# A change to a kernel

A Trainium2 kernel in raw Bass. Each change is traced through the code before it is run; then its result is given, and at the end why.

## The inputs

From the reference program:

~~~python
D_MODEL = 1024
BATCH = 1
SEQ = 1024
DEPTH = 1
DEC_BATCH = 8
DEC_SEQ = 1
PAST_LEN = 8192
PAGE_SIZE = 128
D_MIX = D_MODEL
D_HGRN = D_MIX // 2
D_S5 = D_MIX - D_HGRN
HGRN_HEAD_DIM = 128
HGRN_HEADS = D_HGRN // HGRN_HEAD_DIM
HGRN_CHUNK = 64
S5_GROUP_CH = 16
S5_GROUPS = D_S5 // S5_GROUP_CH
S5_STATE = 64
D_FF = ((8 * D_MODEL // 3 + 127) // 128) * 128
CONV_W = 3
D_IN_PROJ = 4 * D_HGRN + D_S5
ALPHA = (2 * DEPTH) ** 0.25
BETA = (8 * DEPTH) ** -0.25
LN_EPS = 1e-5
RMS_EPS = 1e-6
F_FLOOR = 1e-20
kernel_name = "hymba_hgrn2_s5_convffn_deepnorm_step"
~~~

The reference program's inputs, by name, type and shape:

~~~text
x_prompt: float32 [1, 1024, 1024]
x_sample: float32 [8, 1, 1024]
state_hgrn: float32 [1, 8, 4, 128, 128]
state_s5_re: float32 [1, 8, 32, 64]
state_s5_im: float32 [1, 8, 32, 64]
cache_ffn_conv: float32 [1, 8, 2, 5632]
w_in: float32 [1, 1024, 2560]
hgrn_lb_logits: float32 [1, 512]
hgrn_norm_g: float32 [1, 128]
s5_lambda_re: float32 [1, 32, 64]
s5_lambda_im: float32 [1, 32, 64]
s5_log_dt: float32 [1, 32]
s5_b_re: float32 [1, 32, 64, 16]
s5_b_im: float32 [1, 32, 64, 16]
s5_c_re: float32 [1, 32, 16, 64]
s5_c_im: float32 [1, 32, 16, 64]
s5_d: float32 [1, 512]
w_glu: float32 [1, 512, 512]
w_out: float32 [1, 1024, 1024]
ln1_g: float32 [1, 1024]
ln1_b: float32 [1, 1024]
w_ffn_up: float32 [1, 1024, 5632]
ffn_conv_w: float32 [1, 3, 5632]
ffn_conv_b: float32 [1, 5632]
w_ffn_down: float32 [1, 2816, 1024]
ln2_g: float32 [1, 1024]
ln2_b: float32 [1, 1024]
~~~

## The kernel

This version passes the check below. Parts that the changes do not touch are left out, as marked.

~~~python
import concourse.bass as bass
from concourse import mybir
from contextlib import ExitStack
F32 = mybir.dt.float32
F32R = mybir.dt.float32r
ALU = mybir.AluOpType
ACT = mybir.ActivationFunctionType
P = 128
D = 1024
KD = D // P
TP = 1024
NS = 8
T = TP + NS
NB = 3
CW = T // NB
# ... lines 16 to 20 left out
G = 32
# ... lines 22 to 32 left out
PARTS = [(0, 4), (4, 4), (8, 4), (12, 4), (16, 6)]
NK = max(n for _, n in PARTS[:-1])
# ... lines 35 to 40 left out
PI_SAFE = 3.1415925
# ... lines 42 to 44 left out
LAST = [(m, b) for m in range(2) for b in range(NB)] + [(m, b) for b in range(NB) for m in range(2, KD)]
HELD = 2 * NB
ACT_LEVEL = 6
HB = CH // 2
# ... lines 49 to 54 stand in the diff
def unit_of(kind, h):
    return F_N + 3 * h + kind
DIRECT = (14, 15)
def rows_of(n):
# ... lines 59 to 87 left out
        last = len(rows_of(n)) - 1
# ... lines 89 to 112 left out
        elif step in ("a+", "b+"):
# ... lines 114 to 118 left out
        elif step in ("kt", "kv", "o"):
            o.append((step, h - 1))
        elif step in ("f0", "f1", "f2"):
# ... lines 122 to 157 left out
        elif step in ("zh", "zl"):
# ... lines 159 to 239 left out
        elif s[0] in parts:
# ... lines 241 to 261 left out
    for q, (j0, nk) in enumerate(PARTS[1:]):
# ... lines 263 to 303 left out
    before, user = {}, {}
# ... lines 305 to 313 left out
class Lane:
    def __init__(self, eng, own):
        self.eng, self.own, self.count, self.last = eng, own, {}, None
    def __call__(self, ins, event=None, by=1):
        if isinstance(event, tuple):
            ins.then_inc(event[0], by)
            self.last = event
            return event
        sem = self.own if event is None else event
# ... lines 323 to 325 left out
        self.last = (sem, self.count[key])
        return self.last
    def sync(self, token=None):
        token = token or self.last
        if token:
            self.eng.wait_ge(*token)
def layer(nc, xT, w_units, w_v, w_glu, w_out, w_up, w_dn, s5q, s5p, dskip, lbl, normg, lnp, convp, s0, cache_old,
          yT, hp, s5st, cache_new, hs, cache_row0):
    ctx = ExitStack()
    with ctx:
        def sb(name, shape, dt=F32, c=ctx):
            return c.enter_context(nc.sbuf_tensor(name, shape, dt))
        def sem(name):
            return ctx.enter_context(nc.semaphore(name))
# ... lines 340 to 348 left out
        ones_ln = sb("ones_ln", [P, P])
        eps_rms, eps_ln = sb("eps_rms", [P, 1]), sb("eps_ln", [P, 1])
        lb, oml, lbt = sb("lb", [P, HEADS]), sb("oml", [P, HEADS]), sb("lbt", [P, 3, HEADS])
        ng, ln_sb = sb("ng", [P, 1]), sb("ln_sb", [P, 4, KD])
        psum = ctx.enter_context(nc.psum_tensor("psum", [P, 8, 512], F32))
# ... lines 354 to 363 left out
        lam = sb("lam", [P, 3, G // 2], F32, pa)
# ... lines 365 to 378 left out
        sm = sb("sm", [P, 28, G // 2], F32, pa)
# ... lines 380 to 411 left out
        R = sb("R", [P, KD, T])
# ... lines 413 to 419 left out
        AH, AL = sb("AH", [P, NK, T], F32R), sb("AL", [P, NK, T], F32R)
        TH = sb("TH", [P, 4, KH, QW], F32R)
        RS = sb("RS", [P, T])
        sqacc = RS[:, 0:2 * CW].rearrange("p (i n) -> p i n", i=2)
# ... lines 424 to 429 left out
        hb = [sb(f"hb{i}", [P, T]) for i in range(2)]
# ... lines 431 to 438 left out
        def sems(names):
            return (sem(x) for x in names.split())
        def two(name):
            return [sem(f"{name}{i}") for i in range(2)]
        loaded = two("loaded")
        hi_done, lo_done = sems("hi_done lo_done")
        mm_done = sem("mm_done")
# ... lines 446 to 452 stand in the diff
        x_hi, x_lo = sems("x_hi x_lo")
# ... lines 454 to 460 stand in the diff
        sf_ready, sq_ready, rms_e, o_full, o_out = sems("sf_ready sq_ready rms_e o_full o_out")
        vs_out, vb_in, sn_ready = sems("vs_out vb_in sn_ready")
        dg_used = sem("dg_used")
        ab_rows_in = [sem(f"ab_rows_in{i}") for i in range(HEADS)]
        g_hi, g_lo = sems("g_hi g_lo")
        z_ready, z_hi, z_lo, m_hi, m_lo = sems("z_ready z_hi z_lo m_hi m_lo")
        stage_in = [sem(f"stage_in{m}") for m in range(KD - 2)]
        wo_hi, wo_lo, out_done, out_evac = sems("wo_hi wo_lo out_done out_evac")
        acc1, mean1, xc1, sq1, sq1_low, sq_high = sems("acc1 mean1 xc1 sq1 sq1_low sq_high")
        sq1_all, sq2_all = sems("sq1_all sq2_all")
        var1, rstd1, t1, x1_hi, x1_lo, y_out = sems("var1 rstd1 t1 x1_hi x1_lo y_out")
        last_done, last_evac = sems("last_done last_evac")
# ... lines 473 to 478 stand in the diff
        w_hi, c_lo, w_lo, w_sum = sems("w_hi c_lo w_lo w_sum")
        tile_done, group_done, down_done, piece, mix = sems("tile_done group_done down_done piece mix")
        h_full = two("h_full")
        rs_out = [sem(f"rs_out{i}") for i in range(4)]
        down_evac = sem("down_evac")
        r_saved = two("r_saved")
        t_sum, t_hi, t_lo = sems("t_sum t_hi t_lo")
        block = ctx.enter_context(nc.Block())
        def banks(slot):
            return psum[:, 3 * slot:3 * slot + 3, 0:CW]
# ... lines 489 to 511 left out
        def blk(b):
            return slice(CW * b, CW * b + CW)
        def evacuated_last(m, b):
            return last_evac, LAST.index((m, b)) + 1
        def square(n):
# ... lines 517 to 522 stand in the diff
            i = int(x[2]) - 1
            return raw[int(x[1]) - 1][:, HW * i:HW * i + HW]
        def in_raw(n):
            return loaded[n % 2], 16 * (n // 2 + 1)
# ... lines 527 to 533 left out
        def staged(m):
            return (RS[:, :], ub[0][:, 2:2 + T], ub[1][:, 2:2 + T], hb[1][:, :])[STAGE[m]]
# ... lines 536 to 579 left out
        def _(sp):
# ... lines 581 to 584 left out
            def load_x(k):
                if k >= X_BUFS:
                    sp.wait_ge(x_lo, k - X_BUFS + 1)
                sp.dma_start(xb[k % X_BUFS], xT[k]).then_inc(row_in[k], 16)
# ... lines 589 to 592 left out
            def load_u(c):
                sp.wait_ge(st_out[c % 3], 16 * (c // 3 + 1))
                if c == 0:
                    sp.wait_ge(consts, 1)
# ... lines 597 to 609 left out
            sp.dma_start(lam[:, :, :].rearrange("p f n -> p (f n)"), s5q).then_inc(lam_in, 16)
            for k in range(3, X_BUFS):
                load_x(k)
            for src, dst in ((lbl, lbt[:, 0, :]), (normg, ng[:, :]), (lnp, ln_sb[:, :, :])):
                sp.dma_start(dst, src).then_inc(small_in, 16)
            sp.wait_ge(dconsts, 2)
            for r in range(PR):
                sp.dma_start(dk[32 * r:32 * r + 16, :, :], dskip.rearrange("j (c r q) -> r j c q", r=PR, q=2)[r]).then_inc(small_in, 16)
# ... lines 618 to 623 left out
            for k in range(KD):
                if k == X_BUFS:
                    sp.wait_ge(x_lo, KD)
                sp.dma_start(V[:, k, :], w_v[k]).then_inc(row_in[k], 16)
            sp.dma_start(XS[:, :, :], xT[:, :, TP:T].rearrange("k p n -> p k n")).then_inc(xs_in, 16)
            sp.dma_start(cache_row0, cache_old[:, 1, :]).then_inc(y_out, 16)
            for step in ORDER:
# ... lines 631 to 642 left out
                elif kind == "s5_d" and step[2] == 0:
                    sp.wait_ge(k_ready, 2 * (c + 1))
# ... lines 645 to 713 left out
                elif kind == "res_load":
# ... lines 715 to 717 left out
                    for m in range(KD):
                        sp.dma_start(R[:, m, :], xT[m]).then_inc(row_in[m], 16)
# ... lines 720 to 730 left out
            def weights_in(w):
# ... lines 732 to 736 left out
                else:
                    j0, nk = PARTS[j]
# ... lines 739 to 772 left out
            for b0, b1 in ((0, 2), (2, NB)):
                sp.wait_ge(x1_hi, KD * b1)
                for m in range(KD):
                    sp.dma_start(rscr[m][:, CW * b0:CW * b1], R[:, m, CW * b0:CW * b1]).then_inc(r_saved[b0 // 2], 16)
            for (kind, j), before, nxt in zip(STAGES[1:], STAGES, STAGES[2:] + [None]):
# ... lines 778 to 810 left out
                else:
# ... lines 812 to 815 left out
                    sp.wait_ge(group_done, group_count(JT - 1, GROUPS[-1][0]))
                    for m in range(KD):
                        if m >= 4:
                            weights_in(("last", j, m))
# ... lines 820 to 830 stand in the diff
            sp.wait_ge(hp_saved, 16 * HEADS)
            sp.wait_ge(hs_saved, 16 * HEADS)
            for s in range(2):
                sp.wait_ge(cache_out[s], 16 * JT)
        @block.scalar
        def _(act):
# ... lines 837 to 840 left out
            def split_hi(n, count, slot, width):
# ... lines 842 to 844 left out
                me(act.activation(wh[slot][:, 0:width], raw[slot][:, 0:width], ACT.Copy), hi_done)
            def out_hi(m):
                act.wait_ge(stage_in[m - 2], 16)
                act.wait_ge(*freed(("kv", HEADS - 1, 1)))
                me(act.activation(WOH[m - 2][:, :], WOR[m - 2][:, :], ACT.Copy), wo_hi)
            for k in range(KD):
                act.wait_ge(row_in[k], 16)
                me(act.activation(XH[:, k, :], xb[k % X_BUFS], ACT.Copy), x_hi)
                if k == 0:
                    act.wait_ge(w0_in, 16)
                    me(act.activation(wh[0][:, half_w[0]], raw[0][:, half_w[0]], ACT.Copy), w0_hi)
                if k == 1:
                    act.wait_ge(loaded[0], 16)
# ... lines 858 to 865 stand in the diff
                return psum[:, 6 + b, :], (free[b], k + 1)
            for step in ORDER:
                kind, c = step[0], step[1]
                if kind == "unit":
# ... lines 870 to 873 left out
                    if c < GLU_N:
# ... lines 875 to 886 left out
                        if c < F_N:
                            for b in range(NB):
                                nn = min(CW, TP - b * CW) // L
                                me(act.activation(dst[:, 0:TP].rearrange("p (t n) -> p n t", t=L)[:, 43 * b:43 * b + nn, :],
                                                  psum[:, 3 * s + b, 0:nn * L].rearrange("p (n t) -> p n t", t=L), ACT.Copy))
                            me(act.activation(dst[:, TP:T], psum[:, 3 * s + 2, CW - NS:CW], ACT.Copy), evacuated(c))
# ... lines 893 to 895 left out
                        else:
                            me(act.activation(b3(dst), banks(s), ACT.Copy), evacuated(c))
# ... lines 898 to 966 left out
                elif kind == "o":
# ... lines 968 to 973 left out
                    me(act.activation(O[:, TP:T], ps[:, 0:NS], ACT.Copy), fr)
                    me.sync()
                    for b in range(NB):
                        me(act.activation(KTQ[:, blk(b)], O[:, blk(b)], ACT.Square), sq_ready)
                    exp_and_ln()
                    held["exp_and_ln"] = True
                elif kind == "ms":
# ... lines 981 to 985 left out
                    me(act.activation(KTQ[:, blk(b)], ps[:, 0:CW], ACT.Ln, bias=eps_rms[:, :]), fr)
                    me.sync()
                    me(act.activation(KTQ[:, blk(b)], KTQ[:, blk(b)], ACT.Exp, scale=-0.5), rms_e)
                elif kind == "gelu":
# ... lines 990 to 992 left out
                    me(act.activation(XH[:, c, 0:TP].rearrange("p (n t) -> p n t", t=L), ys[c][:, NS:NS + NL, :], ACT.Copy))
                    me(act.activation(XH[:, c, TP:T], ys[c][:, 0:NS, 0], ACT.Copy), g_hi)
                elif kind == "mix":
                    act.wait_ge(mm_done, OUT_N)
                    if c < HEADS - 1:
                        act.wait_ge(ab_rows_in[c], 16 * (GC + 1))
                        me(act.activation(XH[:, c, :], zb[c], ACT.Copy), m_hi)
                    else:
                        b = step[2]
                        act.wait_ge(o_full, NB * c + b + 1)
                        me(act.activation(XH[:, c, blk(b)], O[:, blk(b)], ACT.Copy), m_hi)
                elif kind == "wv":
                    for k in range(KD):
                        act.wait_ge(row_in[k], 32)
# ... lines 1007 to 1018 stand in the diff
            def hi(w):
                kind, j, x = w
                for u in BEFORE[w]:
                    if u == ("tile", 0, 0) or u == ("tile", 0, 1):
# ... lines 1023 to 1039 left out
                act.activation(dst, src, ACT.Copy).then_inc(w_hi, 1)
            def layer_norm1():
# ... lines 1042 to 1044 left out
                for b in range(NB):
                    for m in range(KD):
                        act.wait_ge(xc1, KD * b + m + 1)
                        n = KD * b + m - SQ_SLOTS
                        if n >= 0:
                            act.wait_ge(*square_used(n))
                        me(act.activation(square(KD * b + m), R[:, m, blk(b)], ACT.Square), sq1)
# ... lines 1052 to 1068 left out
            def evacuate_tile(j, s):
# ... lines 1070 to 1079 left out
                act.activation(b3(ub[s][:, 2:2 + T]), banks(s), ACT.Copy).then_inc(u_full, 1)
                act.activation(b3(hb[s][:, :]), banks(s), ACT.Identity, scale=cp[s][:, 2:3], bias=cp[s][:, 3:4]).then_inc(h_full[s], 1)
            def take(j, name, group, s, b, bank):
                act.wait_ge(group_done, group_count(j, group))
                act.wait_ge(conv_done, 2 * (j - 1) + s + 1)
                act.activation(ubq(s, b), psum[:, bank, 0:QW], ACT.Copy).then_inc(piece, 1)
            def tap(j, s):
# ... lines 1087 to 1094 left out
                act.activation(hb[s][:, :], ub[s][:, 2:2 + T], ACT.Identity, scale=cp[s][:, 2:3], bias=cp[s][:, 3:4]).then_inc(h_full[s], 1)
            def silu(j):
                act.wait_ge(conv_done, 2 * j + 2)
                act.activation(hb[1][:, :], hb[1][:, :], ACT.Silu).then_inc(silu_done, 1)
            def gated_hi(j):
# ... lines 1100 to 1103 left out
                act.activation(gated("H", j - PARTS[q][0]), a_row(j), ACT.Copy).then_inc(a_hi, 1)
            def high(x):
                act.wait_ge(t_sum, T_SUMS.index(x) + 1)
                if x[:2] in ("T1", "T4"):
                    act.wait_ge(tile_done, 2 * (PLAIN - 1))
                act.activation(t_high(x), t_sums(x), ACT.Copy).then_inc(t_hi, 1)
            for s in range(2):
                evacuate_tile(0, s)
            for (kind, j), before, nxt in zip(STAGES[1:], STAGES, STAGES[2:] + [None]):
# ... lines 1113 to 1195 left out
                else:
                    act.wait_ge(group_done, group_count(JT - 1, GROUPS[-1][0]))
                    gated_hi(held_row)
                    for m in range(2, KD):
# ... lines 1200 to 1203 left out
                        n = PARTS[j][1] * P
                        act.activation(XH[:, m, 0:n], raw[m % 2][:, 0:n], ACT.Copy).then_inc(w_hi, 1)
            exp_and_ln()
            for s in range(2):
# ... lines 1208 to 1241 stand in the diff
            def split_lo(n, slot, width):
                pool.wait_ge(hi_done, n + 1)
                me(pool.tensor_tensor(wl[slot][:, 0:width], raw[slot][:, 0:width], wh[slot][:, 0:width].bitcast(F32), ALU.subtract), lo_done)
            me(pool.memset(ident[:, :], 0.0))
            me.sync()
            me(pool.affine_select(out=ident[:, :], in_=ident[:, :], compare_op=ALU.not_equal, fill=1.0, base=0,
# ... lines 1248 to 1254 left out
            me(pool.affine_select(out=wide_masks[:, 0, :], in_=wide_masks[:, 0, :], compare_op=ALU.not_equal, fill=1.0, base=0,
                                  pattern=[[-1, P]], channel_multiplier=1))
            for l, hh in enumerate(LEVELS[:ACT_LEVEL - 1]):
# ... lines 1258 to 1260 left out
                me(pool.affine_select(out=v, in_=v, compare_op=ALU.is_ge, fill=0.0, base=0,
                                      pattern=[[-2 * hh, P // (2 * hh)], [0, hh]], channel_multiplier=1))
                me.sync()
                me(pool.affine_select(out=v, in_=v, compare_op=ALU.is_ge, fill=0.0, base=hh - 1,
                                      pattern=[[2 * hh, P // (2 * hh)], [0, hh]], channel_multiplier=-1),
                   consts if l == ACT_LEVEL - 2 else None)
# ... lines 1267 to 1279 left out
            def add_squares_x1(b, m):
# ... lines 1281 to 1284 left out
                pool.tensor_tensor(a, square(KD * b) if m == 1 else a, square(KD * b + m), ALU.add).then_inc(sq1_low, 1)
            for b in range(NB):
                acc = hb[1][:, blk(b)]
                top = KD - 1 if b < NB - 1 else KD - 2
                for m in range(1, top + 1):
# ... lines 1290 to 1295 left out
                    summed = me(pool.tensor_tensor(acc, R[:, 0, blk(b)] if m == 1 else acc, R[:, m, blk(b)], ALU.add),
                                acc1 if m == top else None)
                    if b and m == 2:
# ... lines 1299 to 1301 left out
                        pool.wait_ge(sq_high, 2 * b)
                        pool.tensor_tensor(sqacc[:, 0, :], sqacc[:, 0, :], sqacc[:, 1, :], ALU.add).then_inc(sq1_all, 1)
            for k in range(1, 5):
                add_squares_x1(NB - 1, k)
            def lo(w):
# ... lines 1307 to 1314 left out
                pool.tensor_tensor(dst, src, high.bitcast(F32), ALU.subtract).then_inc(w_lo, 1)
# ... lines 1316 to 1322 left out
            def add_squares(b, m):
                pool.wait_ge(sq2, KD * b + m + 1)
                a = sqacc[:, 0, :]
                if m == 1 and b:
                    pool.wait_ge(var2, b)
                pool.tensor_tensor(a, square(KD * b) if m == 1 else a, square(KD * b + m), ALU.add).then_inc(sq_used, 1)
# ... lines 1329 to 1335 stand in the diff
                        me.sync(summed)
                    summed = me(pool.tensor_tensor(acc, R[:, 0, blk(b)] if m == 1 else acc, R[:, m, blk(b)], ALU.add),
                                racc2 if m == top else None)
                    if b and m == 3 - b:
                        for k in range(1, 5):
# ... lines 1341 to 1346 stand in the diff
                w_h, w_l = wh[slot][:, k * P:(k + 1) * P], wl[slot][:, k * P:(k + 1) * P]
                for p_, (w, x) in enumerate(((w_h, xh), (w_h, xl), (w_l, xh))):
                    ins = nc.tensor.matmul(psum[:, 3 * slot + b, 0:CW], w, x[:, k, blk(b)],
                                           start=(first and p_ == 0), stop=(last and p_ == 2))
                return ins
            def products(slot, k, xh, xl, first, last, needs=((), (), ())):
                w_h, w_l = wh[slot][:, k * P:(k + 1) * P], wl[slot][:, k * P:(k + 1) * P]
                for p_, (w, x) in enumerate(((w_h, xh), (w_h, xl), (w_l, xh))):
                    for event in needs[p_]:
                        pe.wait_ge(*event)
                    for b in range(NB):
                        ins = nc.tensor.matmul(psum[:, 3 * slot + b, 0:CW], w, x[:, k, CW * b:CW * b + CW],
                                               start=(first and p_ == 0), stop=(last and p_ == 2))
                return ins
            class Use:
                def __init__(self, name):
# ... lines 1363 to 1365 left out
                    self.ps = psum[:, 6 + self.b, :]
                def done(self, ins):
                    ins.then_inc(fill[self.b], 1)
            def out_rows(i, rows):
                m, b = OUTS[i]
                for k in rows:
                    w_h, w_l = (w[m - 2][:, k * P:(k + 1) * P] for w in (WOH, WOL))
                    for p_, (w, x) in enumerate(((w_h, XH), (w_h, XL), (w_l, XH))):
                        last = nc.tensor.matmul(psum[:, out_bank(i), 0:CW], w, x[:, k, blk(b)],
# ... lines 1375 to 1379 left out
            pe.wait_ge(dconsts, 1)
            for i in range(WARM):
                nc.tensor.matmul(psum[:, 5, 0:P], ones_rms[:, :], ones_ln[:, :], start=True, stop=True)
            for step in ORDER:
# ... lines 1384 to 1414 left out
                elif kind == "values":
# ... lines 1416 to 1419 left out
                    for k in range(KD):
                        if c == NC:
                            pe.wait_ge(row_in[k], 32)
# ... lines 1423 to 1431 left out
                elif kind == "s5_k":
                    pe.wait_ge(ca_ready, c + 1)
# ... lines 1434 to 1443 left out
                elif kind == "s5_w":
                    pe.wait_ge(wb_ready, c + 1)
# ... lines 1446 to 1572 left out
            def mean_x1(b):
# ... lines 1574 to 1576 left out
                if b < NB - 1:
                    nc.tensor.matmul(psum[:, 6, 0:CW], ones_ln[:, :], hb[1][:, blk(b)], start=True, stop=True).then_inc(mean1, 1)
# ... lines 1579 to 1581 left out
                nc.tensor.matmul(psum[:, 6, 0:CW], ones_ln[:, :], R[:, KD - 1, blk(b)], start=False, stop=True).then_inc(mean1, 1)
            def variance_x1(b):
                if b < NB - 1:
# ... lines 1585 to 1587 left out
                    nc.tensor.matmul(psum[:, 7, 0:CW], ones_ln[:, :], sqacc[:, 0, :], start=True, stop=True).then_inc(var1, 1)
# ... lines 1589 to 1592 left out
                pe.wait_ge(sq_high, 2 * (b + 1))
                nc.tensor.matmul(psum[:, 7, 0:CW], ones_ln[:, :], sqacc[:, 1, :], start=False, stop=True).then_inc(var1, 1)
# ... lines 1595 to 1654 left out
            def up_pair(j, before):
                e = j - PLAIN
                for name, combo in GROUPS:
# ... lines 1658 to 1688 left out
                    if e == 0 and product_of in ("P4", "P5", "P6", "P7"):
                        x = {"P4": "T4", "P5": "T1", "P6": "T2", "P7": "T3"}[product_of] + name[2]
                        pe.wait_ge(t_lo, T_PARTS.index(x) + 1)
# ... lines 1692 to 1698 left out
            def down(q, before):
                j0, nk = PARTS[q]
                for m in range(KD):
                    pe.wait_ge(*low_done(("down", q, m)))
                    if m == 0:
                        pe.wait_ge(a_lo, j0 + nk)
# ... lines 1705 to 1709 left out
                    for k in range(nk):
                        for b in range(NB):
                            last = three(3 * (m % 2) + b, (wh[m % 4], wl[m % 4]), k, AH[:, k, blk(b)], AL[:, k, blk(b)], k == 0, k == nk - 1)
# ... lines 1713 to 1720 left out
            q, (j0, nk) = len(PARTS) - 1, PARTS[-1]
            def group(i, ks):
                m, b = LAST[i]
                bank = LAST_BANKS[i % HELD]
                for k in ks:
                    r = slice(k * P, (k + 1) * P)
                    w_h, w_l = (wh[m][:, r], wl[m][:, r]) if m < 2 else (XH[:, m, r], XL[:, m, r])
                    for p_, (w, x) in enumerate(((w_h, "H"), (w_h, "L"), (w_l, "H"))):
                        last = nc.tensor.matmul(psum[:, bank, 0:CW], w, gated(x, k)[:, blk(b)],
                                                start=(k == 0 and p_ == 0), stop=(k == nk - 1 and p_ == 2))
                if k == nk - 1:
                    last.then_inc(last_done, 1)
            def mean(b):
# ... lines 1734 to 1740 stand in the diff
                pe.wait_ge(*evacuated_last(KD - 1, b))
                nc.tensor.matmul(psum[:, 6, 0:CW], ones_ln[:, :], R[:, KD - 1, blk(b)], start=False, stop=True).then_inc(mean2, 1)
            def variance(b):
                pe.wait_ge(sq2_all, b + 1)
                if b:
                    pe.wait_ge(rstd2, b)
                nc.tensor.matmul(psum[:, 7, 0:CW], ones_ln[:, :], sqacc[:, 0, :], start=True, stop=True).then_inc(var2, 1)
            for i in range(HELD):
# ... lines 1749 to 1756 left out
                group(i, range(NK))
            for k in range(NK, nk):
                pe.wait_ge(a_lo, j0 + k + 1)
                for i in range(HELD):
                    group(i, [k])
            for i in range(HELD, len(LAST)):
                m, b = LAST[i]
# ... lines 1764 to 1785 stand in the diff
            me = Lane(dve, dve_own)
            TT, TS, STT = dve.tensor_tensor, dve.tensor_scalar, dve.scalar_tensor_tensor
            def use(name):
                b, k = USES[name]
                dve.wait_ge(fill[b], k + 1)
                return psum[:, 6 + b, :], (free[b], k + 1)
            me(dve.memset(ones_rms[:, :], 1.0 / P))
            me(dve.memset(ones_ln[:, :], 1.0 / D), dconsts)
            me(dve.memset(eps_rms[:, :], RMS_EPS))
            me(dve.memset(dk[:, :, :], 0.0))
            me(dve.memset(psum[:, 6:8, 0:P], 0.0))
            me(dve.memset(eps_ln[:, :], LN_EPS), dconsts)
            def do(ins, event=None):
                me(ins, event)
                me.sync()
            def S(i):
                return sm[:, i, :]
            def powers(A, top):
                m, n = 1, A.shape[2]
                while m < top:
                    w = min(m, top - m)
                    src = A[:, :, :, 1:1 + w]
                    f = [A[:, i, :, m:m + 1].unsqueeze(1).to_broadcast([P, 2, n, w]) for i in range(2)]
                    u_ = [x[:, 0:2 * n * w].rearrange("p (i r n) -> p i r n", i=2, r=n) for x in (ta5, tb5)]
                    me(TT(u_[0], src, f[0], ALU.mult))
                    do(TT(u_[1], src, f[1], ALU.mult))
                    me(TT(A[:, 0, :, m + 1:m + 1 + w], u_[0][:, 0], u_[1][:, 1], ALU.subtract))
# ... lines 1813 to 1823 stand in the diff
                do(STT(S(9), S(10), -TWO_PI_2, S(9), ALU.mult, ALU.add))
                do(STT(S(9), S(10), -TWO_PI_3, S(9), ALU.mult, ALU.add))
                me(TS(S(4), S(9), PI_SAFE, -PI_SAFE, ALU.min, ALU.max))
# ... lines 1827 to 1835 stand in the diff
                me(dve.memset(PW[:, 0, :, 0], 1.0))
                me(dve.memset(PW[:, 1, :, 0], 0.0))
                me(dve.memset(E[:, 0, :, 0], 1.0))
                me(dve.memset(E[:, 1, :, 0], 0.0))
                me(TT(S(14), S(8), S(8), ALU.mult))
                do(TT(S(15), lim, lim, ALU.mult))
                ar, ai = PW[:, 0, :, 1], PW[:, 1, :, 1]
                me(TS(S(13), ar, -1.0, None, ALU.add))
                do(TT(S(14), S(14), S(15), ALU.add))
                me(dve.reciprocal(S(14), S(14)))
                me(TT(S(15), S(13), S(8), ALU.mult))
                me(TT(S(16), ai, lim, ALU.mult))
                me(TT(S(17), ai, S(8), ALU.mult))
                do(TT(S(18), S(13), lim, ALU.mult))
                me(TT(S(15), S(15), S(16), ALU.add))
                do(TT(S(17), S(17), S(18), ALU.subtract))
                me(TT(S(5), S(17), S(14), ALU.mult))
                do(TT(S(4), S(15), S(14), ALU.mult))
                x, y = cos, sin
                for i in range(3):
                    ox, oy = S(19 + 2 * i), S(20 + 2 * i)
                    me(TT(S(25), x, x, ALU.mult))
                    me(TT(S(26), y, y, ALU.mult))
                    do(TT(S(27), x, y, ALU.mult))
                    me(TT(ox, S(25), S(26), ALU.subtract))
                    do(TS(oy, S(27), 2.0, None, ALU.mult))
                    x, y = ox, oy
                powers(PW[:, :, :, :], L)
            def split(dst, src, hi):
                return TT(dst, src, hi.bitcast(F32), ALU.subtract)
            for k in range(KD):
# ... lines 1867 to 1869 left out
                    dve.wait_ge(w0_hi, 1)
                    me(split(wl[0][:, half_w[0]], raw[0][:, half_w[0]], wh[0][:, half_w[0]]), w0_lo)
                if 1 <= k <= 2:
                    dve.wait_ge(hi_done, k)
# ... lines 1874 to 1881 stand in the diff
            me.sync()
            me(TT(lb[:, :], lbt[:, 2, :], lbt[:, 2, :], ALU.subtract))
            me.sync()
            me(TS(oml[:, :], lb[:, :], -1.0, 1.0, ALU.mult, ALU.add))
            def s5_prep(c):
# ... lines 1887 to 1892 left out
                for i, (x, y) in enumerate(((bre, bim), (bim, bre))):
                    me(TT(t0[i], x, bc(S(4)), ALU.mult))
                    me(TT(t1[i], y, bc(S(5)), ALU.mult))
# ... lines 1896 to 1898 left out
                me(TT(bb[0][:, :, :], t0[0], t1[0], ALU.subtract))
                do(TT(bb[1][:, :, :], t0[1], t1[1], ALU.add))
# ... lines 1901 to 1904 left out
                do(TT(u1, bj(cim), bt(PWv[:, 1]), ALU.mult))
                do(TT(CA[0][:, :, :, :], u0, u1, ALU.subtract))
                me(TT(u0, bj(cre), bt(PWv[:, 1]), ALU.mult))
                do(TT(u1, bj(cim), bt(PWv[:, 0]), ALU.mult))
                do(STT(CA[1][:, :, :, :].rearrange("p r t j -> p (r t j)"), ta5[:, 0:PR * (L + 1) * 16], -1.0,
                       tb5[:, 0:PR * (L + 1) * 16], ALU.mult, ALU.subtract), ca_ready)
# ... lines 1911 to 1913 left out
                if c == 0:
                    dve.wait_ge(consts, 1)
# ... lines 1916 to 2079 left out
            for step in ORDER:
# ... lines 2081 to 2100 left out
                elif kind == "level":
                    if first_level:
                        dve.wait_ge(consts, 2)
# ... lines 2104 to 2135 left out
                elif kind == "unit" and c >= OUT_N:
                    m = c - OUT_N
                    dve.wait_ge(mm_done, c + 1)
                    dve.wait_ge(row_in[m], 48)
                    me(STT(b3(R[:, m, :]), b3(R[:, m, :]), ALPHA, banks(c % 2), ALU.mult, ALU.add), evacuated(c))
            def evacuate(i):
                m, b = OUTS[i]
                dve.wait_ge(out_done, i + 1)
                dve.wait_ge(row_in[m], 48)
# ... lines 2145 to 2150 left out
            def add_squares(b):
                a = sqacc[:, 1, :]
                for m in (6, 7):
                    dve.wait_ge(sq1, KD * b + m + 1)
                    if m > 6:
                        dve.wait_ge(sq_high, 2 * b + 1)
# ... lines 2157 to 2193 left out
            def low(x):
                dve.wait_ge(t_hi, T_PARTS.index(x) + 1)
                dve.tensor_tensor(t_low(x), t_sums(x), t_high(x).bitcast(F32), ALU.subtract).then_inc(t_lo, 1)
# ... lines 2197 to 2228 left out
            def low_up(j, x):
# ... lines 2230 to 2232 left out
                TT(half(wl, i), src, half(wh, i).bitcast(F32), ALU.subtract).then_inc(c_lo, 1)
            def gated_lo(j):
                dve.wait_ge(a_hi, j + 1)
                k = j - PARTS[part_of(j)][0]
                TT(gated("L", k), a_row(j), gated("H", k).bitcast(F32), ALU.subtract).then_inc(a_lo, 1)
            def conv(j, s):
# ... lines 2239 to 2243 left out
                STT(h_[:, TP:T], w[:, 12:20], w[:, 1:2], h_[:, TP:T], ALU.mult, ALU.add).then_inc(h0_ready, 1)
                dve.wait_ge(h0_ready, 2 * j + s + 1)
                STT(h_[:, 0:TP], u_[:, 0:TP], w[:, 0:1], h_[:, 0:TP], ALU.mult, ALU.add)
                STT(h_[:, TP:T], w[:, 4:12], w[:, 0:1], h_[:, TP:T], ALU.mult, ALU.add).then_inc(conv_done, 1)
            def gate(j):
# ... lines 2249 to 2251 left out
                TT(a_row(j), hb[0][:, :], hb[1][:, :], ALU.mult).then_inc(a_ready, 1)
            def c11(j, p):
                dve.wait_ge(group_done, group_count(j, f"P2{p}"))
                dve.wait_ge(piece, piece_count(j, f"P1{p}"))
                TT(ubq(0, 2 * p), ubq(0, 2 * p), psum[:, p, 0:QW], ALU.add).then_inc(mix, 1)
            def c22(j, p):
                dve.wait_ge(group_done, group_count(j, f"P7{p}"))
                dve.wait_ge(piece, piece_count(j, f"U4{p}"))
                TT(ubq(1, 2 * p + 1), ubq(1, 2 * p + 1), psum[:, 3 + p, 0:QW], ALU.add).then_inc(mix, 1)
            def c21(j, p):
                dve.wait_ge(group_done, group_count(j, f"P4{p}"))
                dve.wait_ge(piece, piece_count(j, f"U2{p}"))
                TT(ubq(1, 2 * p), ubq(1, 2 * p), psum[:, 3 + p, 0:QW], ALU.add).then_inc(mix, 1)
            combine_rows(0, 0)
            conv(0, 0)
            for (kind, j), before, nxt in zip(STAGES[1:], STAGES, STAGES[2:] + [None]):
# ... lines 2268 to 2331 left out
                elif kind == "down":
                    conv(before[1], 1)
                    for m in range(KD):
# ... lines 2335 to 2337 left out
                        if j == 0:
                            STT(r, r, ALPHA, banks(m % 2), ALU.mult, ALU.add).then_inc(down_evac, 1)
# ... lines 2340 to 2359 left out
            def center(b):
                dve.wait_ge(mean2, b + 1)
                for m in range(KD):
                    dve.wait_ge(*evacuated_last(m, b))
                    me(TT(R[:, m, blk(b)], R[:, m, blk(b)], psum[:, 6, 0:CW], ALU.subtract), xc2)
            def add_last_squares(b):
                a = sqacc[:, 1, :]
                if b:
                    dve.wait_ge(var2, b)
                for m in (6, 7):
                    dve.wait_ge(sq2, KD * b + m + 1)
                    if m > 6:
                        dve.wait_ge(sq_high, 2 * (NB + b) + 1)
                    TT(a, square(KD * b + 5) if m == 6 else a, square(KD * b + m), ALU.add).then_inc(sq_high, 1)
            def scale(b, ms=range(KD)):
                dve.wait_ge(rstd2, b + 1)
# ... lines 2376 to 2382 stand in the diff
                if (m, b) == (3, 1):
                    center(0)
                elif (m, b) == (5, 1):
                    add_last_squares(0)
                elif (m, b) == (6, 1):
                    scale(0, range(3))
                elif (m, b) == (7, 1):
                    scale(0, range(3, KD))
# ... lines 2391 to 2404 stand in the diff
def _layout(x_prompt, x_sample, state_hgrn, state_s5_re, state_s5_im, cache_ffn_conv, w_in, hgrn_lb_logits, hgrn_norm_g,
            s5_lambda_re, s5_lambda_im, s5_log_dt, s5_b_re, s5_b_im, s5_c_re, s5_c_im, s5_d, w_glu, w_out, ln1_g, ln1_b,
            w_ffn_up, ffn_conv_w, ffn_conv_b, w_ffn_down, ln2_g, ln2_b):
    import numpy as np
# ... lines 2409 to 2454 left out
~~~

## The check

Each version is built for the chip and then run in the instruction-level simulator with its race detector on. The run must end, and the outputs must be finite and agree with the reference within bounds. A version can fail by a data race, a semaphore race, a deadlock, NaN or inf, wrong values, a read of memory that it has not written, or a refusal by the build. The simulator fills memory that was never written with NaN and refuses most reads of bytes that still belong to an earlier tile.

## Change 1, to the kernel above

~~~diff
--- before.py
+++ after.py
@@ -49,6 +49,13 @@
 SB = CH // 4
 LAST_BANKS = [3 * m + b for m, b in LAST[:HELD]]
 SQ_SLOTS = 6
+END = NB - 1
+SHIFT_OF = 6
+END_SQUARES = (6, 0, 1, 2, 3, 4, 5, 7)
+END_POOL = (0, 1)
+END_ACT = (2, 0, 3, 1, 4)
+END_DVE = (5, 6, 7)
+POOL_SCALED = (6, 7)
 LOW_AFTER = 2
 OUTS = [(m, b) for b in range(NB) for m in range(2, KD)]
 AHEAD = [*range(HEADS, KD), *range(HEADS - 1)]
@@ -446,7 +453,7 @@
         evac = two("evac")
         fill, free = two("fill"), two("free")
         act_own, dve_own, pool_own = sems("act_own dve_own pool_own")
-        small_in, consts, dconsts, lbd, lbe = sems("small_in consts dconsts lbd lbe")
+        small_in, consts, dconsts = sems("small_in consts dconsts")
         xs_in, ks_out = sem("xs_in"), sem("ks_out")
         row_in = [sem(f"row_in{i}") for i in range(KD)]
         w0_in, w0_hi, w0_lo = sems("w0_in w0_hi w0_lo")
@@ -454,7 +461,8 @@
         wv_hi, wv_lo, x_used = sems("wv_hi wv_lo x_used")
         st_out = [sem(f"st_out{i}") for i in range(3)]
         prm_in, (lam_in, u_in, t_in) = two("prm_in"), sems("lam_in u_in t_in")
-        p_dt, p_e, p_ang, p_sin, wb_ready, ca_ready, k_ready = sems("p_dt p_e p_ang p_sin wb_ready ca_ready k_ready")
+        param_asked, param_done = sems("param_asked param_done")
+        wb_ready, ca_ready, k_ready = sems("wb_ready ca_ready k_ready")
         h5_ready, ys_out, s5_full, s5_out = sems("h5_ready ys_out s5_full s5_out")
         fq_in, (sg_in, s0_in, hp_saved, hs_saved) = two("fq_in"), sems("sg_in s0_in hp_saved hs_saved")
         sig_done, sg_done, kf_ready, qp_ready, lv_ready = sems("sig_done sg_done kf_ready qp_ready lv_ready")
@@ -473,6 +481,7 @@
         racc2, mean2, xc2, sq2, sq_used = sems("racc2 mean2 xc2 sq2 sq_used")
         var2, rstd2, t2, y_ready = sems("var2 rstd2 t2 y_ready")
         y_last = sem("y_last")
+        rest_act, t2_pool = sems("rest_act t2_pool")
         cp_in, cache_out = two("cp_in"), two("cache_out")
         halo, u_full, h0_ready, conv_done, silu_done = sems("halo u_full h0_ready conv_done silu_done")
         a_ready, a_hi, a_lo = sems("a_ready a_hi a_lo")
@@ -517,6 +526,8 @@
             if n >= KD * (NB - 1) + SQ_SLOTS:
                 return hb[1][:, blk(n % KD - SQ_SLOTS)]
             return ub[n % SQ_SLOTS // NB][:, blk(n % NB)]
+        end_mean = hb[0][:, blk(0)]
+        end_square = hb[1][:, blk(END)]
         def half(buf, slot):
             return buf[slot // 2][:, HW * (slot % 2):HW * (slot % 2) + HW]
         def raw_half(x):
@@ -820,11 +831,11 @@
                         sp.dma_start(R[:, m, :], rscr[m]).then_inc(row_in[m], 16)
                     store_cache(JT - 1)
             for b in range(NB):
-                for m in range(KD):
-                    if b == NB - 1 and m >= KD - 2:
-                        sp.wait_ge(y_last, m - KD + 3)
+                for n, m in enumerate(range(KD) if b < END else END_ACT + END_DVE):
+                    if b == END and m in END_DVE:
+                        sp.wait_ge(y_last, END_DVE.index(m) + 1)
                     else:
-                        sp.wait_ge(y_ready, KD * b + m + 1)
+                        sp.wait_ge(y_ready, KD * b + n + 1)
                     sp.dma_start(yT[m][:, blk(b)], R[:, m, blk(b)]).then_inc(y_out, 16)
             sp.wait_ge(y_out, 16 * (KD * NB + 1))
             sp.wait_ge(s5_out, 16 * HEADS)
@@ -858,8 +869,8 @@
                     me(act.activation(wh[0][:, half_w[1]], raw[0][:, half_w[1]], ACT.Copy), hi_done)
                 if k == 2:
                     split_hi(1, 1, 1, KD * P)
-            act.wait_ge(lbd, 1)
-            me(act.activation(lbt[:, 1, :], lbt[:, 1, :], ACT.Exp), lbe)
+            act.wait_ge(param_asked, 1)
+            me(act.activation(lbt[:, 1, :], lbt[:, 1, :], ACT.Exp), param_done)
             def use(name):
                 b, k = USES[name]
                 act.wait_ge(fill[b], k + 1)
@@ -1007,12 +1018,12 @@
                         me(act.activation(WVH[:, k, :], V[:, k, :], ACT.Copy), wv_hi)
                 elif kind == "s5_param":
                     act.wait_ge(lam_in, 16)
-                    me(act.activation(sm[:, 0, :], lam[:, 2, :], ACT.Exp), p_dt)
-                    act.wait_ge(p_e, 1)
+                    me(act.activation(sm[:, 0, :], lam[:, 2, :], ACT.Exp), param_done)
+                    act.wait_ge(param_asked, 2)
                     me(act.activation(sm[:, 2, :], sm[:, 1, :], ACT.Exp))
                     me(act.activation(sm[:, 3, :], sm[:, 1, :], ACT.Exp, scale=float(L)))
-                    act.wait_ge(p_ang, 1)
-                    me(act.activation(sm[:, 6:8, :], sm[:, 4:6, :], ACT.Sin), p_sin)
+                    act.wait_ge(param_asked, 3)
+                    me(act.activation(sm[:, 6:8, :], sm[:, 4:6, :], ACT.Sin), param_done)
             def square_used(n):
                 b, m = n // KD, n % KD
                 return (sq1_low, 4 * b + max(m, 1)) if m < 5 else (sq_high, 2 * b + max(m - 5, 1))
@@ -1208,34 +1219,50 @@
                 act.wait_ge(cache_out[s], 16 * JT)
             act.wait_ge(a_lo, JT)
             def squares(b):
-                for m in range(KD):
-                    act.wait_ge(xc2, KD * b + m + 1)
-                    n = KD * b + m - SQ_SLOTS
+                for i, m in enumerate(range(KD) if b < END else END_SQUARES):
+                    if b == END and m >= SHIFT_OF:
+                        act.wait_ge(*evacuated_last(m, b))
+                    else:
+                        act.wait_ge(xc2, KD * b + m + 1)
+                    n = KD * b + i - SQ_SLOTS
                     if 0 <= n < KD * (NB - 1) and n % KD < 5:
                         act.wait_ge(sq_used, 4 * (n // KD) + max(n % KD, 1))
                     elif 0 <= n < KD * (NB - 1):
                         act.wait_ge(sq_high, 2 * (NB + n // KD) + max(n % KD - 5, 1))
-                    me(act.activation(square(KD * b + m), R[:, m, blk(b)], ACT.Square), sq2)
+                    me(act.activation(square(KD * b + i), R[:, m, blk(b)], ACT.Square), sq2)
             def inverse(b):
                 act.wait_ge(var2, b + 1)
                 me(act.activation(hb[0][:, blk(b)], psum[:, 7, 0:CW], ACT.Ln, bias=eps_ln[:, :]))
                 me.sync()
                 me(act.activation(hb[0][:, blk(b)], hb[0][:, blk(b)], ACT.Exp, scale=-0.5), rstd2)
-            def affine(b):
-                for m in range(KD if b < NB - 1 else KD - 2):
-                    act.wait_ge(t2, KD * b + m + 1)
-                    me(act.activation(R[:, m, blk(b)], R[:, m, blk(b)], ACT.Identity,
-                                      scale=ln_sb[:, 2, m:m + 1], bias=ln_sb[:, 3, m:m + 1]), y_ready)
+            def affine(b, m):
+                me(act.activation(R[:, m, blk(b)], R[:, m, blk(b)], ACT.Identity,
+                                  scale=ln_sb[:, 2, m:m + 1], bias=ln_sb[:, 3, m:m + 1]), y_ready)
             squares(0)
             inverse(0)
-            affine(0)
+            for m in range(KD):
+                act.wait_ge(t2, m + 1)
+                affine(0, m)
             squares(1)
             inverse(1)
-            affine(1)
-            act.wait_ge(mean2, NB - 1)
-            squares(2)
-            inverse(2)
-            affine(2)
+            for m in range(KD - len(POOL_SCALED)):
+                act.wait_ge(t2, KD + m + 1)
+                affine(1, m)
+            act.wait_ge(mean2, END)
+            squares(END)
+            act.wait_ge(mean2, NB + 1)
+            me(act.activation(end_square, psum[:, 0, 0:CW], ACT.Square), rest_act)
+            me(act.activation(end_mean, psum[:, 0, 0:CW], ACT.Copy), rest_act)
+            inverse(END)
+            for i, m in enumerate(POOL_SCALED):
+                act.wait_ge(t2_pool, i + 1)
+                affine(1, m)
+            for m in END_ACT:
+                if m in END_POOL:
+                    act.wait_ge(t2_pool, len(POOL_SCALED) + END_POOL.index(m) + 1)
+                else:
+                    act.wait_ge(t2, 2 * KD - len(POOL_SCALED) + m - len(END_POOL) + 1)
+                affine(END, m)
         @block.gpsimd
         def _(pool):
             me = Lane(pool, pool_own)
@@ -1329,7 +1356,7 @@
                 pool.wait_ge(sq_used, 4 * b + m)
             for b in range(NB):
                 acc = hb[1][:, blk(b)]
-                top = KD - 2 if b else KD - 1
+                top = (KD - 1, KD - 2, SHIFT_OF - 1)[b]
                 for m in range(1, top + 1):
                     pool.wait_ge(*evacuated_last(m, b))
                     if m > 1:
@@ -1341,6 +1368,27 @@
                             add_squares(b - 1, k)
                         pool.wait_ge(sq_high, 2 * (NB + b))
                         pool.tensor_tensor(sqacc[:, 0, :], sqacc[:, 0, :], sqacc[:, 1, :], ALU.add).then_inc(sq2_all, 1)
+            pool.wait_ge(rstd2, END)
+            for m in POOL_SCALED:
+                pool.wait_ge(xc2, KD + m + 1)
+                pool.tensor_tensor(R[:, m, blk(1)], R[:, m, blk(1)], hb[0][:, blk(1)], ALU.mult).then_inc(t2_pool, 1)
+            pool.wait_ge(var2, END)
+            a = sqacc[:, 0, :]
+            for i in range(1, 4):
+                pool.wait_ge(sq2, KD * END + i + 1)
+                if i > 1:
+                    me.sync(summed)
+                summed = me(pool.tensor_tensor(a, square(KD * END) if i == 1 else a, square(KD * END + i), ALU.add),
+                            sq2_all if i == 3 else None)
+            pool.wait_ge(rest_act, 2)
+            off = {}
+            for m in END_POOL:
+                pool.wait_ge(xc2, KD * END + m + 1)
+                off[m] = me(pool.tensor_tensor(R[:, m, blk(END)], R[:, m, blk(END)], end_mean, ALU.subtract))
+            pool.wait_ge(rstd2, NB)
+            for m in END_POOL:
+                me.sync(off[m])
+                pool.tensor_tensor(R[:, m, blk(END)], R[:, m, blk(END)], hb[0][:, blk(END)], ALU.mult).then_inc(t2_pool, 1)
         @block.tensor
         def _(pe):
             def product(slot, k, xh, xl, b, first, last):
@@ -1734,7 +1782,7 @@
                 pe.wait_ge(racc2, b + 1)
                 if b:
                     pe.wait_ge(xc2, KD * b)
-                if b == 0:
+                if b == 0 or b == END:
                     nc.tensor.matmul(psum[:, 6, 0:CW], ones_ln[:, :], hb[1][:, blk(b)], start=True, stop=True).then_inc(mean2, 1)
                     return
                 nc.tensor.matmul(psum[:, 6, 0:CW], ones_ln[:, :], hb[1][:, blk(b)], start=True, stop=False)
@@ -1764,22 +1812,30 @@
                 if b == 0:
                     pe.wait_ge(*low_done(("last", q, m)))
                 pe.wait_ge(last_evac, i - HELD + 1)
-                if (m, b) in ((2, 2), (5, 2)):
-                    group(i, range(2))
-                    (mean if m == 2 else variance)(1)
-                    group(i, range(2, nk))
+                if (m, b) in ((2, 2), (5, 2), (6, 2)):
+                    cut = 2 if m == 2 else NK
+                    group(i, range(cut))
+                    if m == 2:
+                        mean(1)
+                    elif m == 5:
+                        variance(1)
+                    else:
+                        mean(END)
+                    group(i, range(cut, nk))
                 else:
                     group(i, range(nk))
                 if (m, b) == (3, 1):
                     mean(0)
                 elif (m, b) == (6, 1):
                     variance(0)
-            mean(NB - 1)
-            pe.wait_ge(rstd2, NB - 1)
-            for m in range(KD - 3):
-                pe.wait_ge(sq2, KD * (NB - 1) + m + 1)
-                nc.tensor.matmul(psum[:, 7, 0:CW], ones_ln[:, :], square(KD * (NB - 1) + m), start=(m == 0), stop=False)
-            pe.wait_ge(sq_high, 4 * NB)
+            for m in range(SHIFT_OF, KD):
+                pe.wait_ge(*evacuated_last(m, END))
+                last = nc.tensor.matmul(psum[:, 0, 0:CW], ones_ln[:, :], R[:, m, blk(END)], start=(m == SHIFT_OF), stop=(m == KD - 1))
+            last.then_inc(mean2, 1)
+            pe.wait_ge(rstd2, END)
+            pe.wait_ge(sq2_all, 3)
+            nc.tensor.matmul(psum[:, 7, 0:CW], ones_ln[:, :], sqacc[:, 0, :], start=True, stop=False)
+            pe.wait_ge(sq_high, 4 * NB + 2)
             nc.tensor.matmul(psum[:, 7, 0:CW], ones_ln[:, :], sqacc[:, 1, :], start=False, stop=True).then_inc(var2, 1)
         @block.vector
         def _(dve):
@@ -1813,11 +1869,11 @@
                     do(TT(A[:, 1, :, m + 1:m + 1 + w], u_[0][:, 1], u_[1][:, 0], ALU.add))
                     m *= 2
             def s5_angle():
-                dve.wait_ge(p_dt, 1)
+                dve.wait_ge(param_done, 2)
                 dve.wait_ge(lam_in, 16)
                 do(TS(S(8), lam[:, 0, :], -1e-4, None, ALU.min))
                 me(TT(S(9), lam[:, 1, :], S(0), ALU.mult))
-                do(TT(S(1), S(8), S(0), ALU.mult), p_e)
+                do(TT(S(1), S(8), S(0), ALU.mult), param_asked)
                 do(TS(S(10), S(9), INV_TWO_PI, ROUND, ALU.mult, ALU.add))
                 do(TS(S(10), S(10), ROUND, None, ALU.subtract))
                 do(STT(S(9), S(10), -TWO_PI_1, S(9), ALU.mult, ALU.add))
@@ -1827,9 +1883,9 @@
                 do(TS(S(11), S(9), 1.5707963267948966, None, ALU.add))
                 do(TS(S(12), S(11), 3.141592653589793, -6.283185307179586, ALU.is_gt, ALU.mult))
                 do(TT(S(11), S(11), S(12), ALU.add))
-                do(TS(S(5), S(11), PI_SAFE, -PI_SAFE, ALU.min, ALU.max), p_ang)
+                do(TS(S(5), S(11), PI_SAFE, -PI_SAFE, ALU.min, ALU.max), param_asked)
             def s5_param():
-                dve.wait_ge(p_sin, 1)
+                dve.wait_ge(param_done, 3)
                 lim, sin, cos, mag = lam[:, 1, :], S(6), S(7), S(2)
                 me(TT(PW[:, 0, :, 1], mag, cos, ALU.mult))
                 me(TT(PW[:, 1, :, 1], mag, sin, ALU.mult))
@@ -1874,8 +1930,8 @@
                     part = half_w[1] if k == 1 else slice(0, KD * P)
                     me(split(wl[k - 1][:, part], raw[k - 1][:, part], wh[k - 1][:, part]), lo_done)
             dve.wait_ge(small_in, 16 * (3 + PR))
-            me(TT(lbt[:, 1, :], lbt[:, 0, :], lbt[:, 0, :], ALU.subtract), lbd)
-            dve.wait_ge(lbe, 1)
+            me(TT(lbt[:, 1, :], lbt[:, 0, :], lbt[:, 0, :], ALU.subtract), param_asked)
+            dve.wait_ge(param_done, 1)
             me(dve.reciprocal(lbt[:, 2, :], lbt[:, 1, :]))
             me.sync()
             me(TT(lbt[:, 2, :], lbt[:, 2, :], lbt[:, 1, :], ALU.mult))
@@ -2376,7 +2432,22 @@
                 for m in ms:
                     dve.wait_ge(xc2, KD * b + m + 1)
                     me(TT(R[:, m, blk(b)], R[:, m, blk(b)], hb[0][:, blk(b)], ALU.mult), t2)
+            def shift(m, event=None):
+                r = R[:, m, blk(END)]
+                return me(STT(r, psum[:, 6, 0:CW], -KD / SHIFT_OF, r, ALU.mult, ALU.add), event)
+            shifted = {}
             for i, (m, b) in enumerate(LAST):
+                if (m, b) == (SHIFT_OF, END):
+                    dve.wait_ge(mean2, NB)
+                    for n in range(SHIFT_OF, KD):
+                        dve.wait_ge(row_in[n], 64)
+                        shifted[n] = shift(n)
+                if (m, b) == (KD - 1, END):
+                    for n in range(SHIFT_OF):
+                        dve.wait_ge(*evacuated_last(n, END))
+                        shift(n, xc2)
+                if b == END and m >= SHIFT_OF:
+                    me.sync(shifted[m])
                 dve.wait_ge(last_done, i + 1)
                 dve.wait_ge(row_in[m], 64)
                 me(TT(R[:, m, blk(b)], R[:, m, blk(b)], psum[:, LAST_BANKS[i % HELD], 0:CW], ALU.add), last_evac)
@@ -2391,14 +2462,33 @@
                     center(1)
                 elif (m, b) == (3, 2):
                     add_last_squares(1)
-                elif (m, b) == (4, 2):
-                    scale(1)
-            center(NB - 1)
-            add_last_squares(NB - 1)
-            scale(NB - 1)
-            for m in range(KD - 2, KD):
-                dve.wait_ge(t2, KD * (NB - 1) + m + 1)
-                r = R[:, m, blk(NB - 1)]
+                elif (m, b) == (5, 2):
+                    scale(1, range(KD - len(POOL_SCALED)))
+            a = sqacc[:, 1, :]
+            base = 2 * (NB + END)
+            dve.wait_ge(var2, END)
+            for n in range(3):
+                dve.wait_ge(sq2, KD * END + n + 6)
+                if n:
+                    dve.wait_ge(sq_high, base + n)
+                TT(a, a if n else square(KD * END + 4), square(KD * END + n + 5), ALU.add).then_inc(sq_high, 1)
+            dve.wait_ge(rest_act, 1)
+            dve.wait_ge(sq_high, base + 3)
+            STT(a, end_square, -float(KD), a, ALU.mult, ALU.add).then_inc(sq_high, 1)
+            later = [m for m in range(KD) if m not in END_POOL]
+            dve.wait_ge(rest_act, 2)
+            off = {}
+            for m in later:
+                r = R[:, m, blk(END)]
+                off[m] = me(TT(r, r, end_mean, ALU.subtract))
+            dve.wait_ge(rstd2, NB)
+            for m in later:
+                me.sync(off[m])
+                r = R[:, m, blk(END)]
+                me(TT(r, r, hb[0][:, blk(END)], ALU.mult), t2)
+            for m in END_DVE:
+                dve.wait_ge(t2, 2 * KD - len(POOL_SCALED) + later.index(m) + 1)
+                r = R[:, m, blk(END)]
                 me(TS(r, r, ln_sb[:, 2, m:m + 1], ln_sb[:, 3, m:m + 1], ALU.mult, ALU.add), y_last)
 _OUTS = [((KD, P, T), "yT"), ((HEADS, P, P), "hp"), ((HEADS, P, 2, PR, NS + 1), "s5st"),
          ((2 * JT, P, 2 + NS), "cache_new"), ((NS, HEADS, P, P), "hs"), ((NS, 2 * FF), "cache_row0")]
~~~

### Trace

1. Hunks, in order.
- Constants: END=2, SHIFT_OF=6, END_SQUARES, END_POOL=(0,1), END_ACT, END_DVE, POOL_SCALED=(6,7).
- Semaphores: lbd, lbe, p_dt, p_e, p_ang, p_sin merge into param_asked, param_done; rest_act, t2_pool are new.
- end_mean = hb[0] block 0, end_square = hb[1] block 2.
- SP: block 2 stores in END_ACT + END_DVE order; y_ready, y_last.
- ACT: parameter semaphores; squares(2) reordered; two new reads of bank 0; affine order; t2, t2_pool.
- Pool: top for b=2 is 5; scaling of rows 6, 7 of block 1; block 2 square sums; rows 0, 1 of block 2.
- PE: mean(2) inside group (6,2); bank 0 rest mean; bank 7 variance.
- DVE: parameter semaphores; shift; the new tail.

2. Merged semaphores. param_asked has only DVE increments: lbt (1, before the ORDER loop), S(1) (2), S(5) (3). param_done has only ACT increments: lbt (1), sm0 (2), Sin (3). DVE waits 1, 2, 3 and ACT waits 1, 2, 3 name the same producers as before. The Trainium skill ("PSUM — Partial Sum Buffer") gives these two queues as strict FIFO.

3. Banks. LAST has i=0..5 held, 6..11 for b=0, 12..17 for b=1, and 18..23 for (2,2)..(7,2). LAST_BANKS=[0..5], so the bank is i%6. The new matmul into bank 0 waits evacuated_last(6,2)=23, beyond bank 0's last evacuation (i=18, count 19). ACT reads bank 0 after `mean2, NB + 1`=4. mean2 counts mean(0)=1, mean(1)=2, mean(2)=3, rest=4. Both ACT reads share one engine, and PE's later writes go to bank 7. Bank 0 has no overlap.

4. Bank 6. mean(2) waits racc2≥3 and xc2≥16, so center(1) has finished reading. The shifts wait mean2≥3. Pool's block 2 sum covers rows 0..5 and needs last_evac 22 (i=21). PE issues mean(2) inside i=22, after group 21, so that count can arrive. DVE at i=21 runs scale(1), which needs rstd2≥2, from variance(1) inside group 21. variance(1) waits sq2_all≥2; pool raises it at b=2, m=1 (`m == 3 - b`) after sq_high 10, from add_last_squares(1) at i=19. No cycle forms.

5. Shift against pool's reads of R. Shifts of rows 0..5 at i=23 follow the `mean2, NB` wait at i=22, which follows racc2≥3. Rows 6, 7 are shifted after row_in 64, and `me.sync(shifted[m])` precedes the add. The tokens are dve_own counts, since event is None. xc2 runs 17..22 for rows 0..5, matching ACT's `xc2, 16+m+1` and pool's 17, 18.

6. Arithmetic. c = (8/6)·(sum of rows 0..5)/1024 is the mean over those 768 features. After the shift, rows 0..5 sum to zero, so the mean of the shifted data equals (rows 6+7)/1024, the bank 0 value μ. The variance is Σx²/1024 − μ². The ones_ln matmul sums 128 partitions of −8μ² over 1024, which is −μ². The scalar -KD/SHIFT_OF = −1.333 and the PSUM first input of STT are legal for DVE, with one PSUM input only.

7. Square slots for b=2. Indices 16..21 use ub slots n%6 = 4,5,0,1,2,3; 22, 23 use hb[1] blk(0), blk(1). Earlier users of those ub slots are 10..15. For i=0..5, n=10..15: n=10,11,12 wait sq_used 6,7,8; n=13,14,15 wait sq_high 9,9,10. Those are block 1's consumers. hb[1] blk(0), blk(1) were read by mean(0), mean(1); `mean2, END`=2 covers both. All eight squares are summed: pool takes 16..19 (waits sq2 18,19,20), DVE takes 20..23 (waits 22,23,24). Row 7's square waits last_evac 24, row 6's waits 23.

8. end_square is hb[1] blk(2), pool's accumulator, read by mean(2). The write follows mean2≥4, and the same skill page has matmuls completing in program order. DVE reads it after rest_act≥1.

9. end_mean is hb[0] blk(0), rstd of block 0. Is its last reader finished? scale(0) read it, and ACT waited t2 up to 8 in affine(0), then up to 14. ACT's own Exp write there is ordered through rstd2→scale→t2. Readers of end_mean wait rest_act≥2.

10. sqacc. Pool's write of slot 0 waits var2≥2, past variance(1)'s read. Slot 1: pool's read at the sq2_all=2 add precedes var2=2, which DVE waits. sq_high: 6 from the first norm, 8, 10, then n=0..2 give 11,12,13 (base=10; waits 11, 12), STT waits 13 and gives 14. PE waits 4·3+2=14. sq2_all: variance(b) waits b+1, so 1 and 2 come from blocks 0, 1, and the new third gives 3. The final bank 7 write waits rstd2≥2, past inverse(1)'s read.

11. Is sq2_all passed through the Lane correctly? `me(ins, sq2_all)` at i=3 keeps a local count of 1 in lines left out, and that token is never synced. Syncs at i=2, 3 use pool_own tokens. In the earlier loop `me.sync(summed)` with m>1 never sees the racc2 token. The sq_used wait inside add_squares is untouched.

12. t2 counts. Block 0 gives 1..8, block 1 rows 0..5 give 9..14, later=[2..7] give 15..20. ACT waits 14+m−2+1: m=2→15, 3→16, 4→17. DVE's END_DVE waits: index 3,4,5 → 18,19,20. t2_pool: rows 6, 7 of block 1 give 1, 2; rows 0, 1 of block 2 give 3, 4; ACT waits 3, 4 for those. Pool's block 1 scaling waits rstd2≥2 and xc2 15, 16.

13. Pool's scaling of R rows 6, 7 of block 1 against ACT's squares of them: rstd2≥2 follows var2, which follows sq_high 10, which follows sq2 16. Pool's own summing reads of row 6 are behind racc2→mean2→xc2. In block 2, the end_mean subtraction overwrites R rows that ACT squared and PE read. rest_act≥2 comes from an ACT instruction after squares(2) in the FIFO queue, and after mean2≥4 for PE's reads of rows 6, 7. For DVE, sq2≥24 is waited explicitly. For pool, sq2≥20 covers indices 16..19, rows 6,0,1,2, so rows 0, 1 are covered. DVE's rows 2..5 were written by shift, seen through xc2→sq2.

14. y_ready: block 0 gives 1..8; block 1 rows 0..5 give 9..14, rows 6, 7 give 15, 16; END_ACT gives 17..21. SP waits 16+n+1 for n=0..4 in the same order (2,0,3,1,4), and y_last 1..3 for rows 5,6,7. The y_out total stays 24+1 DMAs.

15. Tail cycle? ACT squares(2) begins with row 6 (last_evac 23), then xc2 17.., issued by DVE at i=23 before `last_done` 24. PE's rest matmul needs last_evac 24 only. Pool reaches rstd2≥2 after its block 2 sum; inverse(1) does not depend on pool beyond sq2_all 2. ACT's affine(1) rows 0..5 need scale(1) at i=21, which is before mean2≥3 on DVE. inverse(2) needs var2=3, from sq2_all 3 and sq_high 14, both fed by earlier ACT work. One read remains: scale(1) at i=21 waits rstd2 from variance(1), issued within group 21, so both complete.

16. No count mismatch or unordered pair turned up in the printed lines. The riskiest new access is ACT's overwrite of hb[0] blk(0) as end_mean, closed by `act.wait_ge(t2, m + 1)`, with pool's in-place subtraction on R closed by `pool.wait_ge(sq2, KD * END + i + 1)` and `rest_act, 2`. A missed data race ranks first among residual faults, a refusal over the semaphore count is unlikely since the net count falls by two. The version is expected to pass.

Verdict before the run: it passes the check (chance of passing: 82 in 100).

### Result

The version passed the check. It also gave the right result on a Trainium2 chip.

## Why change 1 passed

A near version failed with a data race:

~~~text
PsumBankConflict: PSUM bank conflict (core 0): DVE READ(psum) and the earlier Activation READ(psum) both use PSUM bank 0, partitions 0-31, and nothing orders them: the earlier instruction is Activation instruction #826 and engine DVE is only synchronized with Activation instructions through #825.
Prior Instruction I-3274 : ACT Activation out=[dt.float32@hb0_set:[[1032, 128], [1, 344]]] in=[dt.float32@psum_set:[[4096, 128], [1, 344]], 0, 1, 0] func=ActivationFunctionType.Copy  update:S[rest_act]++1
[cut]
~~~

From that version to this one:

~~~diff
--- before.py
+++ after.py
@@ -2477,8 +2477,9 @@
             STT(a, end_square, -float(KD), a, ALU.mult, ALU.add).then_inc(sq_high, 1)
             later = [m for m in range(KD) if m not in END_POOL]
+            dve.wait_ge(rest_act, 2)
             off = {}
             for m in later:
                 r = R[:, m, blk(END)]
-                off[m] = me(TT(r, r, psum[:, 0, 0:CW], ALU.subtract))
+                off[m] = me(TT(r, r, end_mean, ALU.subtract))
             dve.wait_ge(rstd2, NB)
             for m in later:
~~~

The easiest place to break is PSUM bank 0, which holds the rest mean. The Trainium skill ("PSUM — Partial Sum Buffer") states the rule: two engines on one bank × quadrant at once collide, read against read included, with status 1004 and wrong data. The message applies the same rule.

In the near version DVE subtracted `psum[:, 0, 0:CW]` directly. Its latest wait on ACT was `dve.wait_ge(rest_act, 1)`, met by the `Square` into `end_square`, likely #825. The `Copy` into `end_mean` follows it and reads the same bank. The message names that `Copy`: I-3274, #826, out `hb0_set`, 344 columns (CW = 1032/3), `rest_act++1`. DVE's next wait on ACT, `rstd2, NB`, comes after the subtractions.

The `Copy` still stands in the passing version, but ACT is now the only reader of that mean in bank 0. DVE computes `TT(r, r, end_mean, ALU.subtract)` from SBUF, and `dve.wait_ge(rest_act, 2)` orders that read after the `Copy`, the second increment. Keeping the PSUM read with only the wait added would also order the pair by the code (not run).

The bank's other users are ordered too. The matmul waits `last_evac` 23, past the evacuation at count 19, and ACT waits `mean2, NB + 1` = 4.

The trace in hindsight. Step 3 decided it ("Both ACT reads share one engine"), with step 9 ("Readers of end_mean wait rest_act≥2"). Step 16 named the overwrite of `hb[0]` block 0 as the riskiest access, while the near run points to a second engine on bank 0; step 3 closed that without naming the read-against-read rule. Step 11's Lane count rested on left-out lines, as did step 10's "6 from the first norm". Steps 9 and 13 leaned partly on ACT queue order. The run settles the two doubts in step 16: no race was reported and the build accepted the semaphores. The chip run confirms the arithmetic of step 6.

To carry over. When a change gives a PSUM result to both ScalarE and VectorE, list every instruction that reads the bank and check that the second engine's wait counts up to the first engine's last read, not its first. Two reads collide as well.
